# A change to a kernel

A Trainium2 kernel in Tile for eight cores. Each change is traced through the code before it is run; then its result is given, and at the end why.

## The inputs

From the reference program:

~~~python
D_MODEL = 1024
BATCH = 1
SEQ = 512
DEPTH = 1
S5_WIDTH = 512
S5_GROUP = 16
S5_GROUPS = S5_WIDTH // S5_GROUP
S5_STATE = 64
S5_DT_MIN = 1e-3
S5_DT_MAX = 1e-1
DA_HEADS = 4
DA_HEAD_DIM = 64
DA_V_DIM = 2 * DA_HEAD_DIM
DA_QK_WIDTH = DA_HEADS * 2 * DA_HEAD_DIM
DA_V_WIDTH = DA_HEADS * DA_V_DIM
DA_SUBLN_EPS = 1e-5
Q_BLOCK = 128
RW_HEAD = 64
RW_WIDTH = 512
RW_HEADS = RW_WIDTH // RW_HEAD
RW_DECAY_LORA = 32
RW_A_LORA = 32
RW_V_LORA = 32
RW_G_LORA = 96
RW_LN_EPS = 64e-5
RW_SHIFT_WIDTH = 3 * RW_WIDTH + RW_DECAY_LORA + RW_A_LORA + RW_G_LORA
N_BRANCH = 3
BRANCH_WIDTH = 512
IN_S5_END = S5_WIDTH
IN_Q_END = IN_S5_END + DA_QK_WIDTH
IN_K_END = IN_Q_END + DA_QK_WIDTH
IN_V_END = IN_K_END + DA_V_WIDTH
IN_RW_END = IN_V_END + RW_SHIFT_WIDTH
N_IN = IN_RW_END + N_BRANCH * D_MODEL
RW_R_END = RW_WIDTH
RW_K_END = 2 * RW_WIDTH
RW_V_END = 3 * RW_WIDTH
RW_W_END = RW_V_END + RW_DECAY_LORA
RW_A_END = RW_W_END + RW_A_LORA
NORM_EPS = 1e-6
~~~

The reference program's inputs, by name, type and shape, before any split over the cores:

~~~text
x: bfloat16 [1, 512, 1024]
norm1_g: bfloat16 [1, 1024]
w_in: bfloat16 [1, 1024, 6816]
s5_lambda_re: bfloat16 [1, 32, 64]
s5_lambda_im: bfloat16 [1, 32, 64]
s5_log_dt: bfloat16 [1, 32]
s5_b_re: bfloat16 [1, 32, 64, 16]
s5_b_im: bfloat16 [1, 32, 64, 16]
s5_c_re: bfloat16 [1, 32, 16, 64]
s5_c_im: bfloat16 [1, 32, 16, 64]
s5_d: bfloat16 [1, 512]
s5_w_glu: bfloat16 [1, 512, 512]
da_q_gain: bfloat16 [1, 2, 64]
da_k_gain: bfloat16 [1, 2, 64]
da_lambda: bfloat16 [1, 4, 64]
da_subln_g: bfloat16 [1, 128]
rw_mu: bfloat16 [1, 1696]
rw_w0: bfloat16 [1, 512]
rw_w2: bfloat16 [1, 32, 512]
rw_a0: bfloat16 [1, 512]
rw_a2: bfloat16 [1, 32, 512]
rw_g2: bfloat16 [1, 96, 512]
rw_k_k: bfloat16 [1, 512]
rw_k_a: bfloat16 [1, 512]
rw_r_k: bfloat16 [1, 8, 64]
rw_ln_g: bfloat16 [1, 512]
rw_ln_b: bfloat16 [1, 512]
rw_v0: bfloat16 [0, 512]
rw_v1: bfloat16 [0, 512, 32]
rw_v2: bfloat16 [0, 32, 512]
w_branch: bfloat16 [1, 3, 512, 1024]
w_out: bfloat16 [1, 1024, 1024]
norm2_g: bfloat16 [1, 1024]
w_ffn_in: bfloat16 [1, 1024, 5632]
w_ffn_out: bfloat16 [1, 2816, 1024]
~~~

## The kernel

This version passes the check below. Parts that the changes do not touch are left out, as marked.

~~~python
import contextlib
import itertools
import math
import re
import numpy as np
import ml_dtypes
import concourse.bass as bass
from concourse import mybir
BF = mybir.dt.bfloat16
F = mybir.dt.float32
I32 = mybir.dt.int32
AF = mybir.ActivationFunctionType
ALU = mybir.AluOpType
AX = mybir.AxisListType
A8 = ("core_a", "core_b", "hbm")
GROUPS = [list(range(8))]
def input_shard_spec():
    return {
        "s5_lambda_re": (None, A8, None),
        "s5_lambda_im": (None, A8, None),
        "s5_log_dt": (None, A8),
        "s5_b_re": (None, A8, None, None),
# ... lines 23 to 39 left out
def _consts():
    i = np.arange(128)[:, None]
    j = np.arange(128)[None, :]
    same = (i // 64) == (j // 64)
    cols = {}
    cols["ident"] = (i == j)
    cols["blk"] = same
    cols["blkc"] = (i == j) - same / 64.0
    cols["mean128"] = np.full((128, 1), 1 / 128.0)
    cols["pair"] = (i % 64) == (j % 64)
    up = same & (i < j)
    upi = same & (i <= j)
    cols["mask4"] = np.concatenate([up, upi, up, upi], 1)
    for s in (1, 2, 4, 8, 16, 32):
        m = ((i // (2 * s)) == (j // (2 * s))) & ((i // s) % 2 == 1) & ((j // s) % 2 == 0)
        cols["low%d" % s] = m
    cols["up1"] = cols["low1"].T
    cols["blk2"] = (i // 64) == np.arange(2)[None, :]
    rst = np.ones((128, 256))
    rst[:, ::64] = 0.0
    cols["rst"] = rst
    off = {}
    ii = np.arange(128)[:, None]
    for n_ in ("E1",):
        e1 = np.zeros((128, 4, 240))
        for g in range(4):
            for c in range(16):
                e1[16 * g + c, g, 112 + c] = 1
        cols["E1"] = e1.reshape(128, -1)
    rr = np.zeros((128, 8, 112))
    for t in range(8):
        for c in range(16):
            rr[16 * t + c, t, 48 + c] = 1
    cols["RR"] = rr.reshape(128, -1)
    cols["J"] = (ii % 16 == j % 16) & (ii // 16 == 7 - j // 16)
    cols["nv"] = np.broadcast_to(np.concatenate([np.arange(9), 8 * np.arange(1, 65)])[None, :], (128, 73))
    mats = []
    n = 0
    for k, v in cols.items():
        v = np.asarray(v, np.float32)
        off[k] = (n, v.shape[1])
        n += v.shape[1]
        mats.append(v)
    tab = np.concatenate(mats, 1).astype(ml_dtypes.bfloat16)
    kk = np.arange(256)[None, :]
    qi = np.arange(128)[:, None]
    lo_t = np.where(kk <= qi, 0.0, -1e30)
    hi_t = np.where(kk <= 128 + qi, 0.0, -1e30)
    one, zero = np.ones((128, 1)), np.zeros((128, 1))
    am = np.stack([np.concatenate(v, 1) for v in ((lo_t, hi_t, one, zero), (hi_t, lo_t, zero, one))], 0).astype(ml_dtypes.bfloat16)
    return tab, off, am
_ORDER = (
    "R42WR4B5RBRBRB2RB2RBRBR3BRBR6BRBR3BR3BR5B4RBR25WR8BARBRARBR2AR2AR2AR3AWA2B3ARAR3AWA13B4ABAR2BR2ABABARBABABRAB2"
    "RBAB2RB2A10RBAR4ARARBARAR2ABR3BRBARARBRABRABRA33RBAR2AB2A10B10R3B5ARB3RBAB2R2WARABRB2AB3A21RA5RA4WAR3A2RARARAR"
    "B3RB3A2B4RBWB26ABAR4B5AB2RB9R2ARBAWARA2B6RB7AB3R2ABA5R4BR4B15RB9RBRBRB2R12BRARBR5BR7B2R4BRBABRB3ABR7B8RAR4ABAR"
    "BR7BR5BA3RA2BR7ABAR5B3AB24RB11R7B27R2B2R3BABRBA4R3ABR4B2ABR5BRBAR7B9AR5BRBAR7BR6BR11BR5BR27BR5BR6BR5BR2BR4B3RB"
    "R2BRABAR2BRAB2R3BA3R2ABRAR5A3RBR4BRBRBRBRBRBRBRBRBR3BA7B5ARB2A5BAB25A5R2"
)
def _merge(streams, order):
    for key, n in re.findall(r"([A-Z])(\d*)", order):
        for _ in range(int(n or 1)):
            next(streams[key], None)
    for g in streams.values():
        for _ in g:
            pass
def kernel(tc, ins, outs):
    nc = tc.nc
    V, S, PE, P = nc.vector, nc.scalar, nc.tensor, nc.gpsimd
    SP = nc.sync
    tab, off, am = _consts()
    tab_d = nc.inline_tensor(tab, name="ctab")
    am_d = nc.inline_tensor(am, name="amask")
    with (
        tc.sbuf_pool(name="c", bufs=1) as cp,
        tc.sbuf_pool(name="w", bufs=2) as wp,
        tc.psum_pool(name="psr", bufs=4) as pr_,
        tc.psum_pool(name="psb", bufs=1) as pb_,
        tc.psum_pool(name="psa", bufs=3) as pa_,
        contextlib.ExitStack() as es,
    ):
        def T(shape, dt=BF, name=None, tag=None):
            return cp.tile(shape, dt, name=name, tag=tag or name)
        def PS(shape, dt=F):
            return pr_.tile(shape, dt, name="ps", tag="ps")
        def PB(shape, dt=F):
            return pb_.tile(shape, dt, name="pb", tag="pb")
        def PA(shape, dt=F):
            return pa_.tile(shape, dt, name="pa", tag="pa")
        ncol = tab.shape[1]
        ct = T([128, ncol], BF, "ct")
        def C(name, n=None):
            o, w = off[name]
            return ct[:, o:o + (n or w)]
        ctr = itertools.count()
        def rsq(y, x):
            t = T([128, 8], F, "nt%d" % next(ctr))
            n = x.shape[1]
            V.tensor_scalar(out=y.bitcast(I32), in0=x.bitcast(I32), scalar1=-0.5, scalar2=float(0x5F3759DF), op0=ALU.mult, op1=ALU.add)
            yield
            for _ in range(2):
                V.tensor_tensor(out=t[:, 0:n], in0=y, in1=y, op=ALU.mult)
                yield
                V.scalar_tensor_tensor(out=t[:, 0:n], in0=t[:, 0:n], scalar=-0.5, in1=x, op0=ALU.mult, op1=ALU.mult)
                yield
                V.scalar_tensor_tensor(out=y, in0=t[:, 0:n], scalar=1.5, in1=y, op0=ALU.add, op1=ALU.mult)
                yield
        def now(gen):
            for _ in gen:
                pass
        xs = []
        xin = ins["x"][0].rearrange("(t p) d -> t p d", p=128)
        for t in range(4):
            x_t = T([128, 1024], BF, "x%d" % t)
            (SP if t < 2 else S).dma_start(out=x_t[:], in_=xin[t])
            xs.append(x_t)
        S.dma_start(out=ct[:, 0:128], in_=tab_d[:, 0:128])
        pid_pe = PE.partition_id()
        pid = SP.partition_id()
        prg = T([8, 128], BF, "prg")
        S.dma_start(out=prg[:], in_=ins["norm1_g"][0].rearrange("(k p) -> k p", p=128))
# ... lines 160 to 162 left out
        S.dma_start(out=ct[:, off["nv"][0]:], in_=tab_d[:, off["nv"][0]:])
        ldt = T([128, 4], BF, "ldt")
        P.dma_start(out=ldt[:], in_=ins["s5_log_dt"][0:1, :].to_broadcast([128, 4]))
        P.dma_start(out=prB[0:2, :], in_=ins["s5_lambda_re"][0].rearrange("(s g) p -> s (g p)", s=2))
        P.dma_start(out=prB[2:4, :], in_=ins["s5_lambda_im"][0].rearrange("(s g) p -> s (g p)", s=2))
# ... lines 168 to 171 left out
        RW = 2048
        def loadw(name, start, n):
            t_ = T([128, 8, n], BF, name)
            SP.dma_start(out=t_[:], in_=wi[:, :, bass.ds(start, n)] if not isinstance(start, int) else wi[:, :, start:start + n])
            return t_
# ... lines 177 to 181 left out
        xT = T([128, 8, 514], BF, "xT")
        rsB = T([128, 514], F, "rsB")
        Bz = T([128, 2, 2, 240], BF, "Bz")
        Bp = T([128, 4, 2, 64], BF, "Bp")
        Kp = T([128, 4, 2, 64], BF, "Kp")
# ... lines 187 to 189 left out
        def row2(eng, tile_, r, ap):
            eng.dma_start(out=tile_[r:r + 1, :].rearrange("o (d c) -> o d c", d=2), in_=ap.unsqueeze(1).to_broadcast([1, 2, 64]))
        def setrow(tile_, names):
            for i, n in enumerate(names):
                prow[n] = (tile_, i)
# ... lines 195 to 202 left out
        wr = loadw("wr", RW + pid * 64, 64)
        wv = loadw("wv", RW + 1024 + pid * 64, 64)
        SP.dma_start(out=ct[:, 128:off["E1"][0]], in_=tab_d[:, 128:off["E1"][0]])
# ... lines 206 to 212 left out
        P.dma_start(out=prA[4:5, 0:96], in_=mu[0:1, 1600:1696])
# ... lines 214 to 217 left out
        P.dma_start(out=g2w[:], in_=ins["rw_g2"][0])
# ... lines 219 to 221 left out
        SP.dma_start(out=br_[:], in_=ins["s5_b_re"][0].rearrange("(s g) p c -> (g p) s c", s=2))
        SP.dma_start(out=bi_[:], in_=ins["s5_b_im"][0].rearrange("(s g) p c -> (g p) s c", s=2))
# ... lines 224 to 227 left out
        SP.dma_start(out=ct[:, off["E1"][0]:off["nv"][0]], in_=tab_d[:, off["E1"][0]:off["nv"][0]])
# ... lines 229 to 231 left out
        amk = T([128, 514], BF, "amk")
        SP.dma_start(out=amk[:], in_=am_d[bass.ds(par, 1), :, :].rearrange("o p k -> p (o k)"))
        SP.dma_start(out=prC[0:1, :], in_=ins["da_q_gain"][0:1].rearrange("o a b -> o (a b)"))
        SP.dma_start(out=prC[1:2, :], in_=ins["da_k_gain"][0:1].rearrange("o a b -> o (a b)"))
        SP.dma_start(out=prC[2:3, :], in_=ins["da_subln_g"][0:1, :])
        SP.dma_start(out=prC[3:7, :].rearrange("g (q c) -> g q c", q=8), in_=ins["s5_d"][0].rearrange("(g c) -> g c", g=4).unsqueeze(1).to_broadcast([4, 8, 16]))
        lvB = T([128, 4, 64], BF, "lvB")
        SP.dma_start(out=lvB[:].rearrange("p a b -> p (a b)"), in_=ins["da_lambda"].rearrange("o a b -> o (a b)").to_broadcast([128, 256]))
        wglu = T([128, 8, 64], BF, "wglu")
        wbA = T([128, 8, 128], BF, "wbA")
        wbB = T([128, 4, 128], BF, "wbB")
        wbC = T([128, 8, 128], BF, "wbC")
        for h in range(2):
            SP.dma_start(out=wglu[64 * h:64 * h + 64], in_=ins["s5_w_glu"][0].rearrange("(r c) m -> c r m", c=64))
        wg = [loadw("wg%d" % n, 3744 + n * 1024 + pid * 128, 128) for n in range(3)]
        for h in range(2):
            SP.dma_start(out=wbA[64 * h:64 * h + 64], in_=ins["w_branch"][0, 0].rearrange("(r c) m -> c r m", c=64))
            SP.dma_start(out=wbC[64 * h:64 * h + 64], in_=ins["w_branch"][0, 2].rearrange("(r c) m -> c r m", c=64))
        SP.dma_start(out=wbB[:], in_=ins["w_branch"][0, 1].rearrange("(r c) m -> c r m", c=128))
        wo = T([128, 8, 1024], BF, "wo")
        SP.dma_start(out=wo[:], in_=ins["w_out"][0].rearrange("(r c) m -> c r m", c=128))
        xr = T([128, 512], BF, "xr")
        g2B = T([128, 512], BF, "g2B")
        for h in range(2):
            SP.dma_start(out=xr[64 * h:64 * h + 64, :], in_=ins["x"][0, bass.ds(pid * 64, 64), 512 * h:512 * h + 512])
            SP.dma_start(out=g2B[64 * h:64 * h + 64, :], in_=ins["norm2_g"][0:1, 512 * h:512 * h + 512].to_broadcast([64, 512]))
        wfg = T([128, 8, 352], BF, "wfg")
        wfu = T([128, 8, 352], BF, "wfu")
        wfi = ins["w_ffn_in"][0].rearrange("(k p) c -> p k c", p=128)
        SP.dma_start(out=wfg[:], in_=wfi[:, :, bass.ds(pid * 352, 352)])
        SP.dma_start(out=wfu[:], in_=wfi[:, :, bass.ds(pid * 352 + 2816, 352)])
        yga, yaa, yba, yca = (T([128, 8, 256], BF, n) for n in ("yga", "yaa", "yba", "yca"))
        ma = T([128, 8, 64], BF, "ma")
        AG = "R p f -> S p R f"
        def bcast(cc, i, dst, src, **kw):
            n = cc.remote_dma_broadcast_einops(dst, src, remote_sem=cc.sems[i], **kw)
            cc.wait_inc(cc.sems[i], n, acquire=[dst])
        cc1 = es.enter_context(tc.collective(replica_groups=GROUPS, shared_outs=[yga[:], yaa[:], yba[:], yca[:], ma[:]], sems=5))
        ident = C("ident")
        V.memset(kc[:], 0.0)
        S.activation(kc[:, 7:8], kc[:, 6:7], AF.Exp)
        idf = T([128, 128], F, "idf")
        P.tensor_copy(idf[:], ident)
        prf = T([128, 128], F, "prf")
        g1c = T([128, 8], F, "g1c")
        ss = T([128, 4], F, "ss")
        mse = T([128, 4], F, "mse")
        rs1 = T([128, 4], F, "rs1")
        pgc = PS([128, 8], BF)
        PE.transpose(pgc[:], prg[:], ident[0:8, 0:8])
        V.tensor_copy(g1c[:], pgc[:])
        def bcol(dst, col_):
            PE.matmul(dst, col_.to_broadcast([128, 128]), idf[:], start=True, stop=True)
        def gfold(eng, w_ap, n):
            eng.tensor_tensor(out=w_ap, in0=w_ap, in1=g1c[:].unsqueeze(2).to_broadcast([128, 8, n]), op=ALU.mult)
        pcs = {}
        def col(name):
            t_, r = prow[name]
            return pcs[t_][:, r:r + 1]
        def pcol(nm, t_, ps):
            pp = ps([128, 32], BF)
            PE.transpose(pp[:], t_[:], ident[0:32, 0:32])
            pc = T([128, 32], F, "pc" + nm)
            V.tensor_copy(pc[:], pp[:])
            pcs[nm] = pc
            return pc
        def bcol2(dst, c2):
            for c in range(2):
                PE.matmul(dst[64 * c:64 * c + 64], c2[:, c:c + 1].to_broadcast([128, 64]), idf[:], start=True, stop=True)
        whl = T([128, 4, 8, 128], BF, "whl")
        gt = T([128, 3, 512], BF, "gt")
        pcd = T([128, 16], F, "pcd")
        pcA_d = T([128, 16], F, "pcA_d")
        def proj_fold(w, m0, m):
            z = PS([128, 257])
            for k in range(8):
                for h in range(2):
                    PE.matmul(z[64 * h:64 * h + 64, :], w[:, k, m0:m0 + m], xT[:, k, 1 + 256 * h:258 + 256 * h], start=k == 0, stop=k == 7)
                    yield
            return z
        def shift(z, mi, out, h, p=128, sfx=""):
            zs = T([128, 257], F, "zs" + sfx)
            if h is None:
                V.tensor_tensor(out=zs[:], in0=z[:], in1=rsF[:], op=ALU.mult)
                yield
            else:
                V.tensor_tensor(out=zs[0:p], in0=z[0:p], in1=rsB[0:p, 1 + 256 * h:258 + 256 * h], op=ALU.mult)
                yield
            t1 = T([128, 256], F, "sh" + sfx)
            S.activation(t1[0:p, :], zs[0:p, 1:257], AF.Copy, scale=pcA_d[0:p, mi:mi + 1])
            yield
            V.scalar_tensor_tensor(out=out, in0=zs[0:p, 0:256], scalar=pcs["A"][0:p, mi:mi + 1], in1=t1[0:p, :], op0=ALU.mult, op1=ALU.add)
            yield
# ... lines 325 to 329 left out
        def stream_r():
            for t in range(4):
                junk = wp.tile([128, 1024], BF, name="junk")
                pt = PS([128, 8, 128], BF)
                for k in range(8):
                    PE.transpose(pt[:, k, :], xs[t][:, 128 * k:128 * k + 128], ident)
                    yield
                if t % 2 == 0:
                    S.activation(junk[:], xs[t][:], AF.Square, accum_out=ss[:, t:t + 1])
                    yield
                    V.tensor_copy(xT[:, :, 2 + 128 * t:130 + 128 * t], pt[:])
                    yield
                else:
                    V.scalar_tensor_tensor(out=junk[:], in0=xs[t][:], scalar=1.0, in1=xs[t][:], op0=ALU.mult, op1=ALU.mult, accum_out=ss[:, t:t + 1])
                    yield
                    S.copy(xT[:, :, 2 + 128 * t:130 + 128 * t], pt[:])
                    yield
            V.tensor_scalar(out=mse[:], in0=ss[:], scalar1=1.0 / 1024, scalar2=1e-6, op0=ALU.mult, op1=ALU.add)
            yield
            gfold(V, wlo[:, :, 0:64], 64)
            yield
            yield from rsq(rs1[:], mse[:])
            prb = PS([128, 512])
            for t in range(4):
                bcol(prb[:, 128 * t:128 * t + 128], rs1[:, t:t + 1])
                yield
            gfold(V, wk[:], 64)
            yield
            V.tensor_copy(rsF[0:64, 1:257], prb[0:64, 0:256])
            yield
            V.tensor_copy(rsF[64:128, :], prb[64:128, 255:512])
            yield
            S.copy(rsB[:, 2:514], prb[:])
            yield
            zl = yield from proj_fold(wlo, 0, 64)
            zk = yield from proj_fold(wk, 0, 64)
            gfold(V, wr[:], 64)
            yield
            gfold(V, wv[:], 64)
            yield
            zr = yield from proj_fold(wr, 0, 64)
            zv = yield from proj_fold(wv, 0, 64)
            pc = pcol("A", prA, PA)
            yield
            V.tensor_scalar(out=pcA_d[:, 0:5], in0=pc[:, 0:5], scalar1=-1.0, scalar2=1.0, op0=ALU.mult, op1=ALU.add)
            yield
            V.tensor_scalar(out=pcA_d[:, 5:7], in0=pc[:, 5:7], scalar1=0.5, scalar2=None, op0=ALU.mult)
            yield
            V.tensor_scalar(out=pcA_d[:, 7:8], in0=col("k_a"), scalar1=-1.0, scalar2=1.0, op0=ALU.mult, op1=ALU.add)
            yield
            k_ = T([128, 256], BF, "k_")
            lo = T([128, 256], BF, "lo")
            yield from shift(zl, 3, lo[:], None)
            yield from shift(zk, 1, k_[:], None)
            kk2 = wp.tile([128, 256], BF, name="kk2", tag="t5")
            S.activation(kk2[:], k_[:], AF.Square, scale=col("k_k"))
            yield
            pkk = PS([128, 2, 2])
            for j in range(2):
                PE.matmul(pkk[:, j, :], kk2[:, 128 * j:128 * j + 128], C("blk2"), start=True, stop=True)
                yield
            kns = T([128, 8], F, "kns")
            V.tensor_scalar(out=kns[:, 0:4], in0=pkk[:].rearrange("p a b -> p (a b)"), scalar1=1e-24, scalar2=None, op0=ALU.max)
            yield
            yield from rsq(kns[:, 4:8], kns[:, 0:4])
            kn = PS([128, 256])
            for j in range(2):
# ... lines 397 to 400 left out
            yield
            yield from shift(zr, 0, r_[:], None)
            yield from shift(zv, 2, v_[:], None)
            lot = T([128, 256], BF, "lot")
            S.activation(lot[:], lo[:], AF.Tanh)
# ... lines 406 to 436 left out
            PL = T([128, 4], F, "PL")
# ... lines 438 to 441 left out
            AR = T([128, 2, 2, 128], BF, "AR")
# ... lines 443 to 447 left out
            def j2(ap):
                return ap.rearrange("p (j t) -> p j t", j=2)
            def c4(ap):
                return ap.rearrange("p (c t) -> p c t", c=4)
# ... lines 452 to 470 left out
            MB = T([128, 4, 512], BF, "MB")
            Tm = [T([128, 2, 128], BF, "Tm%d" % h) for h in range(2)]
            TT = [T([128, 2, 128], BF, "TT%d" % h) for h in range(2)]
            idb = ident.unsqueeze(1).to_broadcast([128, 2, 128])
            def mk(name):
                return C(name).unsqueeze(1).to_broadcast([128, 2, 128])
# ... lines 477 to 512 left out
            def tk(i):
                return ptk[:, i].rearrange("p j (h c) -> p h j c", h=2)
# ... lines 515 to 530 left out
            for lv in (2, 4, 8, 16, 32):
                for h in range(2):
                    pg = PS([128, 2, 128])
                    for j in range(2):
                        PE.matmul(pg[:, j, :], MB[:, 2 * h + j, 0:128], Tm[h][:, j, :], start=True, stop=True)
                        yield
                    Gm = wp.tile([128, 2, 128], BF, name="Gm%d" % h)
                    V.tensor_tensor(out=Gm[:], in0=pg[:], in1=mk("low%d" % lv), op=ALU.mult)
                    yield
                    pT2 = PS([128, 2, 2, 128])
                    pTT, pT = pT2[:, 0], pT2[:, 1]
                    for j in range(2):
                        PE.matmul(pTT[:, j, :], ident, TT[h][:, j, :], start=True, stop=False)
                        yield
                        PE.matmul(pTT[:, j, :], Gm[:, j, :], TT[h][:, j, :], start=False, stop=True)
                        yield
                        if lv < 32:
                            PE.matmul(pT[:, j, :], TT[h][:, j, :], ident, start=True, stop=False)
                            yield
                            PE.matmul(pT[:, j, :], TT[h][:, j, :], Gm[:, j, :], start=False, stop=True)
                            yield
                    V.tensor_copy(TT[h][:], pTT)
# ... lines 553 to 556 left out
            WU = T([128, 4, 2, 64], BF, "WU")
            for h in range(2):
                pWU = PS([128, 2, 128])
                for j in range(2):
                    b = 2 * h + j
                    PE.matmul(pWU[:, j, :], TT[h][:, j, :], AXt[:, b].rearrange("p a c -> p (a c)"), start=True, stop=True)
                    yield
                V.tensor_copy(WU[:, 2 * h:2 * h + 2].rearrange("p b a c -> p b (a c)"), pWU[:])
                yield
            dg = T([128, 4, 64], BF, "dg")
            for h in range(2):
                hs = slice(64 * h, 64 * h + 64)
                V.tensor_tensor(out=dg[hs], in0=ident[hs, hs].unsqueeze(1).to_broadcast([64, 4, 64]), in1=PL[hs].unsqueeze(2).to_broadcast([64, 4, 64]), op=ALU.mult)
                yield
            QT = T([128, 256], BF, "QT")
            Mt = T([128, 4, 64], BF, "Mt")
            Cs = T([128, 4, 64], F, "Cs")
            Sb = T([128, 4, 64], BF, "Sb")
            pCM = PS([128, 2, 4, 64])
            pMt, pC = pCM[:, 0], pCM[:, 1]
            pQ = PS([128, 256])
            yp = [PS([128, 256]) for h in range(2)]
            for h in range(2):
                hs = slice(64 * h, 64 * h + 64)
                for j in range(2):
                    b = 2 * h + j
                    for c2 in range(2):
                        c = 2 * b + c2
                        if c == 7:
                            continue
                        hd, sl = (c + 1) // 4, (c + 1) % 4
                        PE.matmul(pC[64 * hd:64 * hd + 64, sl, :], Bp[:, b, c2, :], WU[:, b, 1, :], start=True, stop=False)
                        yield
                        PE.matmul(pC[64 * hd:64 * hd + 64, sl, :], Kp[:, b, c2, :], Vt[:, b, :], start=False, stop=True)
                        yield
                    PE.matmul(pMt[hs, 2 * j:2 * j + 2, :], WU[:, b, 0, :], Bp[:, b].rearrange("p a c -> p (a c)"), start=True, stop=True)
                    yield
                for j in range(2):
                    b = 2 * h + j
                    PE.matmul(pQ[hs, 128 * j:128 * j + 128], WU[:, b, 0, :], MB[:, b, 128:256], start=True, stop=True)
                    yield
                for j in range(2):
                    b = 2 * h + j
                    PE.matmul(yp[h][hs, 128 * j:128 * j + 128], WU[:, b, 1, :], MB[:, b, 128:256], start=j == 0, stop=False, skip_group_check=True)
                    yield
                    PE.matmul(yp[h][hs, 128 * j:128 * j + 128], Vt[:, b, :], MB[:, b, 384:512], start=False, stop=False, skip_group_check=True)
                    yield
                V.tensor_tensor(out=Mt[hs], in0=pMt[hs], in1=dg[hs], op=ALU.add)
                yield
                V.tensor_tensor(out=j2(QT[hs]), in0=j2(pQ[hs]), in1=AR[hs, :, 1, :], op=ALU.add)
                yield
            S.copy(Sb[0:64, 1, :], pC[0:64, 1, :])
# ... lines 609 to 613 left out
            for c in range(1, 8):
                h, ci = c // 4, c % 4
                hs = slice(64 * h, 64 * h + 64)
                if c < 7:
                    hd, sl = (c + 1) // 4, (c + 1) % 4
                    ds_ = slice(64 * hd, 64 * hd + 64)
                    pS = PS([128, 64])
                    PE.matmul(pS[ds_, :], Mt[hs, ci, :], Sb[hs, ci, :], start=True, stop=True)
                    yield
                    V.tensor_tensor(out=Sb[ds_, sl, :], in0=pS[ds_, :], in1=Cs[ds_, sl, :], op=ALU.add)
                    yield
                PE.matmul(yp[h][hs, 64 * ci:64 * ci + 64], Sb[hs, ci, :], QT[hs, 64 * ci:64 * ci + 64], start=False, stop=ci == 3, skip_group_check=True)
                yield
            ysb = T([128, 256], BF, "ysb")
# ... lines 628 to 634 left out
            ysq = wp.tile([128, 256], BF, name="ysq", tag="t5")
# ... lines 636 to 662 left out
        def stream_b():
# ... lines 664 to 672 left out
            def s(i):
                return sp[:, :, i]
# ... lines 675 to 721 left out
            E_ = T([128, 2, 2, 9], F, "E_")
# ... lines 723 to 756 left out
            def bv3(i):
                return bw[:, i, :].rearrange("p (s c) -> p s c", s=2)
# ... lines 759 to 775 left out
            CA = T([128, 2, 2, 9, 16], BF, "CA")
            def cprod(dst, n, a, neg):
                sh = [128, 2, n, 16]
                t1 = T([128, 2, 9, 16], F, "cp1")
                t2 = T([128, 2, 9, 16], F, "cp2")
                def e(i):
                    return E_[:, i, :, 0:n].unsqueeze(3).to_broadcast(sh)
                def b(i):
                    return a(i).unsqueeze(2).to_broadcast(sh)
# ... lines 785 to 811 left out
            RR = C("RR").rearrange("p (i m) -> p i m", i=8)
# ... lines 813 to 817 left out
            U = T([128, 4, 64], BF, "U")
# ... lines 819 to 867 left out
            X = T(sh4, BF, "X")
# ... lines 869 to 951 left out
            tg = wp.tile([128, 256], BF, name="tg")
# ... lines 953 to 967 left out
        def stream_a():
# ... lines 969 to 1067 left out
            for j in range(2):
                n = 256 * (j + 1)
                pr = []
                for c in range(2):
# ... lines 1072 to 1082 left out
                    pe_ = wp.tile([128, 512], BF, name="pe%d" % c, tag=("junk", "xn")[c])
# ... lines 1084 to 1094 left out
                for b in range(2 * (j + 1)):
                    PE.transpose(patt[:, 2 * j + b, :], pr[1][:, 128 * b:128 * b + 128], ident)
                    yield
            atT = T([128, 6, 128], BF, "atT")
            V.tensor_copy(atT[:], patt[:])
            yield
            po = PA([128, 256])
            for j in range(2):
                for b in range(2 * (j + 1)):
                    PE.matmul(po[:, 128 * j:128 * j + 128], vt[:, b, :], atT[:, 2 * j + b, :], start=b == 0, stop=b == 2 * j + 1)
                    yield
            osq = T([128, 256], BF, "osq")
            S.activation(osq[:], po[:], AF.Square)
            yield
            pos = PA([128, 2])
            for j in range(2):
                PE.matmul(pos[:, j:j + 1], osq[:, 128 * j:128 * j + 128], C("mean128", 1), start=True, stop=True)
# ... lines 1112 to 1114 left out
            yield
            yield from rsq(os_[:, 2:4], os_[:, 0:2])
            orp = PA([128, 256])
            for j in range(2):
                bcol(orp[:, 128 * j:128 * j + 128], os_[:, 2 + j:3 + j])
# ... lines 1120 to 1125 left out
            yield
            bcast(cc1, 2, yba[:], ob[:], repeat=AG)
            yield
        def stream_w():
            gfold(P, wlo[:, :, 64:160], 96)
            yield
            for i, w_ in enumerate((wkk, wq)):
                P.tensor_tensor(out=whl[:, 2 * i], in0=w_[:], in1=g1c[:].unsqueeze(2).to_broadcast([128, 8, 128]), op=ALU.mult)
                yield
            gfold(P, wvv[:], 128)
            yield
            for n in range(3):
                gfold(P, wg[n][:], 128)
                yield
            P.tensor_copy(prf[:], C("pair"))
            yield
        with tc.manual_schedule(engines={mybir.EngineType.PE, mybir.EngineType.Activation, mybir.EngineType.DVE, mybir.EngineType.Pool}):
            _merge({"R": stream_r(), "B": stream_b(), "A": stream_a(), "W": stream_w()}, _ORDER)
        wfod = ins["w_ffn_out"][0].rearrange("(r q) m -> q r m", q=352)
        shared = ["x0", "x1", "x2", "x3", "Bz", "sX1", "sX2", "wq", "wkk", "wvv", "wlo", "wg0", "wg1", "wg2"]
        wfo = {}
        i = 0
        for t in range(3):
            n = min(128, 352 - 128 * t)
            for q in range(2):
                if t == 0:
                    wt = T([128, 4, 1024], BF, "wfoq%d" % q, tag=("xT", "whl")[q])
                    SP.dma_start(out=wt[0:n], in_=wfod[128 * t:128 * t + n, 4 * q:4 * q + 4])
                    for r in range(4):
                        wfo[t, 4 * q + r] = wt[:, r, :]
                    continue
                rs_ = list(range(4 * q, 4 * q + 4))
                if (t, q) == (2, 1):
                    wt = T([128, 2, 1024], BF, "wfop", tag="MB")
                    SP.dma_start(out=wt[0:n], in_=wfod[128 * t:128 * t + n, 6:8])
                    wfo[t, 6], wfo[t, 7] = wt[:, 0, :], wt[:, 1, :]
                    rs_ = rs_[:2]
                for r in rs_:
                    wt = T([128, 1024], BF, "wfo%d" % i, tag=shared[i])
                    SP.dma_start(out=wt[0:n], in_=wfod[128 * t:128 * t + n, r])
                    wfo[t, r] = wt
                    i += 1
        mg = T([128, 512], F, "mg")
        mgb = T([128, 512], BF, "mgb")
        pB = PS([128, 512])
        for t in range(4):
            for hd in range(4):
                PE.matmul(pB[:, 128 * t:128 * t + 128], wbB[:, hd, :], yba[:, 2 * hd + (0, 1, 1, 0)[t], 128 * (t // 2):128 * (t // 2) + 128], start=hd == 0, stop=hd == 3)
        V.tensor_tensor(out=mg[:], in0=pB[:], in1=gt[:, 1, :], op=ALU.mult)
        for (w_, ya, n, last) in ((wbA, yaa, 0, False), (wbC, yca, 2, True)):
            pr = [PS([128, 256]) for h in range(2)]
            for r in range(8):
                for h in range(2):
                    hs = slice(64 * h, 64 * h + 64)
                    PE.matmul(pr[h][:], w_[hs, r, :], ya[hs, r, :], start=r == 0, stop=r == 7)
            for h in range(2):
                sl = slice(256 * h, 256 * h + 256)
                tm = wp.tile([128, 256], F, name="tm", tag="sh")
                V.tensor_tensor(out=tm[:], in0=pr[h][:], in1=gt[:, n, sl], op=ALU.mult)
                V.tensor_tensor(out=(mgb if last else mg)[:, sl], in0=tm[:], in1=mg[:, sl], op=ALU.add)
        bcast(cc1, 4, ma[:], mgb[:].rearrange("p (s f) -> p s f", s=8), rearrange="R p S f -> S p R f")
        es.close()
        ha = T([128, 8, 512], BF, "ha", tag="hT")
        aat = [T([128, 8, 64], BF, "aa%d" % t) for t in range(3)]
        cc2 = es.enter_context(tc.collective(replica_groups=GROUPS, shared_outs=[ha[:]] + [a[:] for a in aat], sems=5))
        px = PS([128, 512])
        for r in range(8):
            for h in range(2):
                PE.matmul(px[64 * h:64 * h + 64, :], ma[:, r, :], wo[:, r, 512 * h:512 * h + 512], start=r == 0, stop=r == 7)
        x2 = T([128, 512], F, "x2r", tag="gt")
        V.tensor_tensor(out=x2[:], in0=px[:], in1=xr[:], op=ALU.add)
        jk = T([128, 512], BF, "jk", tag="ks2")
        s2 = T([128, 1], F, "s2")
        S.activation(jk[:], x2[:], AF.Square, accum_out=s2[:])
        ps2 = PS([128, 1])
        PE.matmul(ps2[:], prf[:], s2[:], start=True, stop=True)
        r2 = T([128, 1], F, "r2")
        x2m = T([128, 1], F, "x2m")
        V.tensor_scalar(out=x2m[:], in0=ps2[:], scalar1=1.0 / 1024, scalar2=1e-6, op0=ALU.mult, op1=ALU.add)
        now(rsq(r2[:], x2m[:]))
        h2 = T([128, 512], BF, "h2", tag="kT")
        V.scalar_tensor_tensor(out=h2[:], in0=x2[:], scalar=r2[:], in1=g2B[:], op0=ALU.mult, op1=ALU.mult)
        ph2 = PS([128, 4, 128], BF)
        for j in range(4):
            PE.transpose(ph2[:, j, :], h2[:, 128 * j:128 * j + 128], ident)
        h2T = T([128, 4, 128], BF, "h2T")
        V.tensor_copy(h2T[:], ph2[:])
        bcast(cc2, 0, ha[:], h2T[:].rearrange("p j q -> p (j q)"), repeat=AG)
        hav = ha[:].rearrange("p r (j h q) -> p r j h q", j=4, h=2)
        px3 = PS([128, 512])
        aas = []
        for t in range(3):
            n = min(128, 352 - 128 * t)
            pg = PS([128, 512])
            pu_ = PS([128, 512])
            for (w_, dst) in ((wfg, pg), (wfu, pu_)):
                for k in range(8):
                    PE.matmul(dst[0:n, :], w_[:, k, 128 * t:128 * t + n], hav[:, :, k % 4, k // 4, :], start=k == 0, stop=k == 7)
            sl_ = wp.tile([128, 512], F, name="sl", tag="junk")
            S.activation(sl_[0:n, :], pg[0:n, :], AF.Silu)
            aT = T([128, 512], BF, "aT%d" % t, tag=("Bp", "Kp", "AXt")[t])
            if n < 128:
                P.memset(aT[n:128, :], 0.0)
            V.tensor_tensor(out=aT[0:n, :], in0=pu_[0:n, :], in1=sl_[0:n, :], op=ALU.mult)
            aa = aat[t]
            bcast(cc2, 1 + t, aa[:], aT[:].rearrange("p (s f) -> p s f", s=8), rearrange="R p S f -> S p R f")
            aas.append((aa, n))
        for t in range(3):
            aa, n = aas[t]
            for r in range(8):
                for h in range(2):
                    PE.matmul(px3[64 * h:64 * h + 64, :], aa[0:n, r, :], wfo[t, r][0:n, 512 * h:512 * h + 512], start=t == 0 and r == 0, stop=t == 2 and r == 7)
        of = T([128, 512], BF, "of", tag="ks2")
        V.tensor_tensor(out=of[:], in0=px3[:], in1=x2[:], op=ALU.add)
        oa = ha
        bcast(cc2, 4, oa[:], of[:], repeat=AG)
        for h in range(2):
            SP.dma_start(out=outs[0][0, :, 512 * h:512 * h + 512].rearrange("(r q) f -> q r f", r=8), in_=oa[64 * h:64 * h + 64])
~~~

## The check

Each version is built for the chip and then run in the instruction-level simulator with its race detector on. The run must end, and the outputs must be finite and agree with the reference within bounds. A version can fail by a data race, a semaphore race, a deadlock, NaN or inf, wrong values, a read of memory that it has not written, or a refusal by the build. The simulator fills memory that was never written with NaN and refuses most reads of bytes that still belong to an earlier tile. Tile gives a tile its slot at its first write; tiles of one tag take their slots in the order in which the code first writes them, while other ready work may be reordered; a deadlock over slots is found when the kernel is built.

## Change 1, to the kernel above

~~~diff
--- before.py
+++ after.py
@@ -89,19 +89,18 @@
     am = np.stack([np.concatenate(v, 1) for v in ((lo_t, hi_t, one, zero), (hi_t, lo_t, zero, one))], 0).astype(ml_dtypes.bfloat16)
     return tab, off, am
 _ORDER = (
-    "R42WR4B5RBRBRB2RB2RBRBR3BRBR6BRBR3BR3BR5B4RBR25WR8BARBRARBR2AR2AR2AR3AWA2B3ARAR3AWA13B4ABAR2BR2ABABARBABABRAB2"
-    "RBAB2RB2A10RBAR4ARARBARAR2ABR3BRBARARBRABRABRA33RBAR2AB2A10B10R3B5ARB3RBAB2R2WARABRB2AB3A21RA5RA4WAR3A2RARARAR"
-    "B3RB3A2B4RBWB26ABAR4B5AB2RB9R2ARBAWARA2B6RB7AB3R2ABA5R4BR4B15RB9RBRBRB2R12BRARBR5BR7B2R4BRBABRB3ABR7B8RAR4ABAR"
-    "BR7BR5BA3RA2BR7ABAR5B3AB24RB11R7B27R2B2R3BABRBA4R3ABR4B2ABR5BRBAR7B9AR5BRBAR7BR6BR11BR5BR27BR5BR6BR5BR2BR4B3RB"
-    "R2BRABAR2BRAB2R3BA3R2ABRAR5A3RBR4BRBRBRBRBRBRBRBRBR3BA7B5ARB2A5BAB25A5R2"
+    "F4R15B2R5WR13BR15BRB3F17R5BR7BR3BR7B2R4BR5BR3BR3WRBR7ABR20B2R28WR2A4F6RBRAR2B2RAR2ARA2BA6RA2BABA2RB2F13R2ARB2A"
+    "BAR2BRB3ARBARARB4ABABAB4R3B2AB5ARABABRBRABRBA3RAB2ARB2A2B2RB2ARAB2ABA2RBR6ARBRABR2BRB2RB2R3BR2BRBRBR2BRBRB2R4B"
+    "RBR4BR2ABRBRBR2BAR2BR2BR2B3RBR2AB6ARB2RBR7BRB2RB13RBRBR6B4ABRB3RB4RB4RBRB13RB2ABR6BR5BRB10RB14R3BR2BR3AR2BR2B2"
+    "R2B3R2BAF9R3ARBARB6R3B4RBAB2ABRBARARARBRARBAR2ABR2ARA2R2ARABA6WRBAR7A2R2AR2BRBA3BABR2ABRBRARBRAR2B3AB9R2AWB3RA"
+    "B5ARB4RABRB2AB3R2B6AB5RB3AB6RB6R2WB4RAR4BABRB5RBRBR4AB10RABA2BA2R2A3RA2RA2R2A3R4A3R3WRA2RA3BARA4RA5RABA4B3ABAR"
+    "4ARB2RABA4R6A3R2BA2BA5R2BR2BAR3ARB2A2RA2RBARA2B2RA3R2A2BA3RABA2R2BABRBA2BR3AB3ABABR2ABABRA2BRBRBRABAB4R4BR6BRB"
+    "4A3B2AB3ABA2B2ARABARWRBABRA4B3A2RA2R2AB3RBA2"
 )
 def _merge(streams, order):
     for key, n in re.findall(r"([A-Z])(\d*)", order):
         for _ in range(int(n or 1)):
             next(streams[key], None)
-    for g in streams.values():
-        for _ in g:
-            pass
 def kernel(tc, ins, outs):
     nc = tc.nc
     V, S, PE, P = nc.vector, nc.scalar, nc.tensor, nc.gpsimd
@@ -112,13 +111,24 @@
     with (
         tc.sbuf_pool(name="c", bufs=1) as cp,
         tc.sbuf_pool(name="w", bufs=2) as wp,
-        tc.psum_pool(name="psr", bufs=4) as pr_,
-        tc.psum_pool(name="psb", bufs=1) as pb_,
-        tc.psum_pool(name="psa", bufs=3) as pa_,
+        tc.psum_pool(name="psr", bufs=3) as pr_,
+        tc.psum_pool(name="psb", bufs=2) as pb_,
+        tc.psum_pool(name="psa", bufs=2) as pa_,
+        tc.psum_pool(name="psf", bufs=1) as pf_,
         contextlib.ExitStack() as es,
     ):
         def T(shape, dt=BF, name=None, tag=None):
             return cp.tile(shape, dt, name=name, tag=tag or name)
+        fz = T([128, 2], BF, "fz")
+        V.memset(fz[:], 0.0)
+        pf = pf_.tile([128, 512], F, name="pf")
+        def warm(n, cols):
+            for _ in range(n):
+                PE.matmul(pf[:, 0:cols], fz[:, 0:1].to_broadcast([128, 128]), fz[:, 0:1].to_broadcast([128, cols]), start=True, stop=True)
+        def warmer():
+            while True:
+                yield
+                warm(1, 256)
         def PS(shape, dt=F):
             return pr_.tile(shape, dt, name="ps", tag="ps")
         def PB(shape, dt=F):
@@ -277,6 +287,7 @@
         ss = T([128, 4], F, "ss")
         mse = T([128, 4], F, "mse")
         rs1 = T([128, 4], F, "rs1")
+        warm(10, 512)
         pgc = PS([128, 8], BF)
         PE.transpose(pgc[:], prg[:], ident[0:8, 0:8])
         V.tensor_copy(g1c[:], pgc[:])
@@ -363,12 +374,6 @@
             yield
             zl = yield from proj_fold(wlo, 0, 64)
             zk = yield from proj_fold(wk, 0, 64)
-            gfold(V, wr[:], 64)
-            yield
-            gfold(V, wv[:], 64)
-            yield
-            zr = yield from proj_fold(wr, 0, 64)
-            zv = yield from proj_fold(wv, 0, 64)
             pc = pcol("A", prA, PA)
             yield
             V.tensor_scalar(out=pcA_d[:, 0:5], in0=pc[:, 0:5], scalar1=-1.0, scalar2=1.0, op0=ALU.mult, op1=ALU.add)
@@ -380,7 +385,13 @@
             k_ = T([128, 256], BF, "k_")
             lo = T([128, 256], BF, "lo")
             yield from shift(zl, 3, lo[:], None)
+            gfold(V, wr[:], 64)
+            yield
+            zr = yield from proj_fold(wr, 0, 64)
             yield from shift(zk, 1, k_[:], None)
+            gfold(V, wv[:], 64)
+            yield
+            zv = yield from proj_fold(wv, 0, 64)
             kk2 = wp.tile([128, 256], BF, name="kk2", tag="t5")
             S.activation(kk2[:], k_[:], AF.Square, scale=col("k_k"))
             yield
@@ -1140,7 +1151,7 @@
             P.tensor_copy(prf[:], C("pair"))
             yield
         with tc.manual_schedule(engines={mybir.EngineType.PE, mybir.EngineType.Activation, mybir.EngineType.DVE, mybir.EngineType.Pool}):
-            _merge({"R": stream_r(), "B": stream_b(), "A": stream_a(), "W": stream_w()}, _ORDER)
+            _merge({"R": stream_r(), "B": stream_b(), "A": stream_a(), "W": stream_w(), "F": warmer()}, _ORDER)
         wfod = ins["w_ffn_out"][0].rearrange("(r q) m -> q r m", q=352)
         shared = ["x0", "x1", "x2", "x3", "Bz", "sX1", "sX2", "wq", "wkk", "wvv", "wlo", "wg0", "wg1", "wg2"]
         wfo = {}
@@ -1165,79 +1176,86 @@
                     SP.dma_start(out=wt[0:n], in_=wfod[128 * t:128 * t + n, r])
                     wfo[t, r] = wt
                     i += 1
-        mg = T([128, 512], F, "mg")
-        mgb = T([128, 512], BF, "mgb")
-        pB = PS([128, 512])
-        for t in range(4):
-            for hd in range(4):
-                PE.matmul(pB[:, 128 * t:128 * t + 128], wbB[:, hd, :], yba[:, 2 * hd + (0, 1, 1, 0)[t], 128 * (t // 2):128 * (t // 2) + 128], start=hd == 0, stop=hd == 3)
-        V.tensor_tensor(out=mg[:], in0=pB[:], in1=gt[:, 1, :], op=ALU.mult)
-        for (w_, ya, n, last) in ((wbA, yaa, 0, False), (wbC, yca, 2, True)):
-            pr = [PS([128, 256]) for h in range(2)]
+        with tc.manual_schedule(engines={mybir.EngineType.PE}):
+            mg = T([128, 512], F, "mg")
+            mgb = T([128, 512], BF, "mgb")
+            pB = PS([128, 512])
+            for t in range(4):
+                for hd in range(4):
+                    PE.matmul(pB[:, 128 * t:128 * t + 128], wbB[:, hd, :], yba[:, 2 * hd + (0, 1, 1, 0)[t], 128 * (t // 2):128 * (t // 2) + 128], start=hd == 0, stop=hd == 3)
+            V.tensor_tensor(out=mg[:], in0=pB[:], in1=gt[:, 1, :], op=ALU.mult)
+            for (w_, ya, n, last, pool) in ((wbA, yaa, 0, False, PA), (wbC, yca, 2, True, PB)):
+                pr = [pool([128, 256]) for h in range(2)]
+                for r in range(8):
+                    for h in range(2):
+                        hs = slice(64 * h, 64 * h + 64)
+                        PE.matmul(pr[h][:], w_[hs, r, :], ya[hs, r, :], start=r == 0, stop=r == 7)
+                for h in range(2):
+                    sl = slice(256 * h, 256 * h + 256)
+                    tm = wp.tile([128, 256], F, name="tm", tag="sh")
+                    V.tensor_tensor(out=tm[:], in0=pr[h][:], in1=gt[:, n, sl], op=ALU.mult)
+                    V.tensor_tensor(out=(mgb if last else mg)[:, sl], in0=tm[:], in1=mg[:, sl], op=ALU.add)
+            bcast(cc1, 4, ma[:], mgb[:].rearrange("p (s f) -> p s f", s=8), rearrange="R p S f -> S p R f")
+            es.close()
+            ha = T([128, 8, 512], BF, "ha", tag="hT")
+            aat = [T([128, 8, 64], BF, "aa%d" % t) for t in range(3)]
+            cc2 = es.enter_context(tc.collective(replica_groups=GROUPS, shared_outs=[ha[:]] + [a[:] for a in aat], sems=5))
+            warm(5, 512)
+            px = PS([128, 512])
             for r in range(8):
                 for h in range(2):
-                    hs = slice(64 * h, 64 * h + 64)
-                    PE.matmul(pr[h][:], w_[hs, r, :], ya[hs, r, :], start=r == 0, stop=r == 7)
+                    PE.matmul(px[64 * h:64 * h + 64, :], ma[:, r, :], wo[:, r, 512 * h:512 * h + 512], start=r == 0, stop=r == 7)
+            x2 = T([128, 512], F, "x2r", tag="gt")
+            V.tensor_tensor(out=x2[:], in0=px[:], in1=xr[:], op=ALU.add)
+            jk = T([128, 512], BF, "jk", tag="ks2")
+            s2 = T([128, 1], F, "s2")
+            S.activation(jk[:], x2[:], AF.Square, accum_out=s2[:])
+            warm(5, 512)
+            ps2 = PS([128, 1])
+            PE.matmul(ps2[:], prf[:], s2[:], start=True, stop=True)
+            r2 = T([128, 1], F, "r2")
+            x2m = T([128, 1], F, "x2m")
+            V.tensor_scalar(out=x2m[:], in0=ps2[:], scalar1=1.0 / 1024, scalar2=1e-6, op0=ALU.mult, op1=ALU.add)
+            now(rsq(r2[:], x2m[:]))
+            h2 = T([128, 512], BF, "h2", tag="kT")
+            V.scalar_tensor_tensor(out=h2[:], in0=x2[:], scalar=r2[:], in1=g2B[:], op0=ALU.mult, op1=ALU.mult)
+            warm(7, 512)
+            ph2 = PS([128, 4, 128], BF)
+            for j in range(4):
+                PE.transpose(ph2[:, j, :], h2[:, 128 * j:128 * j + 128], ident)
+            h2T = T([128, 4, 128], BF, "h2T")
+            V.tensor_copy(h2T[:], ph2[:])
+            bcast(cc2, 0, ha[:], h2T[:].rearrange("p j q -> p (j q)"), repeat=AG)
+            warm(8, 512)
+            hav = ha[:].rearrange("p r (j h q) -> p r j h q", j=4, h=2)
+            px3 = PS([128, 512])
+            aas = []
+            for t in range(3):
+                n = min(128, 352 - 128 * t)
+                pg = PA([128, 512])
+                pu_ = PB([128, 512])
+                for (w_, dst) in ((wfg, pg), (wfu, pu_)):
+                    for k in range(8):
+                        PE.matmul(dst[0:n, :], w_[:, k, 128 * t:128 * t + n], hav[:, :, k % 4, k // 4, :], start=k == 0, stop=k == 7)
+                sl_ = wp.tile([128, 512], F, name="sl", tag="junk")
+                S.activation(sl_[0:n, :], pg[0:n, :], AF.Silu)
+                aT = T([128, 512], BF, "aT%d" % t, tag=("Bp", "Kp", "AXt")[t])
+                if n < 128:
+                    P.memset(aT[n:128, :], 0.0)
+                V.tensor_tensor(out=aT[0:n, :], in0=pu_[0:n, :], in1=sl_[0:n, :], op=ALU.mult)
+                aa = aat[t]
+                bcast(cc2, 1 + t, aa[:], aT[:].rearrange("p (s f) -> p s f", s=8), rearrange="R p S f -> S p R f")
+                aas.append((aa, n))
+            for t in range(3):
+                aa, n = aas[t]
+                if t:
+                    warm(4, 512)
+                for r in range(8):
+                    for h in range(2):
+                        PE.matmul(px3[64 * h:64 * h + 64, :], aa[0:n, r, :], wfo[t, r][0:n, 512 * h:512 * h + 512], start=t == 0 and r == 0, stop=t == 2 and r == 7)
+            of = T([128, 512], BF, "of", tag="ks2")
+            V.tensor_tensor(out=of[:], in0=px3[:], in1=x2[:], op=ALU.add)
+            oa = ha
+            bcast(cc2, 4, oa[:], of[:], repeat=AG)
             for h in range(2):
-                sl = slice(256 * h, 256 * h + 256)
-                tm = wp.tile([128, 256], F, name="tm", tag="sh")
-                V.tensor_tensor(out=tm[:], in0=pr[h][:], in1=gt[:, n, sl], op=ALU.mult)
-                V.tensor_tensor(out=(mgb if last else mg)[:, sl], in0=tm[:], in1=mg[:, sl], op=ALU.add)
-        bcast(cc1, 4, ma[:], mgb[:].rearrange("p (s f) -> p s f", s=8), rearrange="R p S f -> S p R f")
-        es.close()
-        ha = T([128, 8, 512], BF, "ha", tag="hT")
-        aat = [T([128, 8, 64], BF, "aa%d" % t) for t in range(3)]
-        cc2 = es.enter_context(tc.collective(replica_groups=GROUPS, shared_outs=[ha[:]] + [a[:] for a in aat], sems=5))
-        px = PS([128, 512])
-        for r in range(8):
-            for h in range(2):
-                PE.matmul(px[64 * h:64 * h + 64, :], ma[:, r, :], wo[:, r, 512 * h:512 * h + 512], start=r == 0, stop=r == 7)
-        x2 = T([128, 512], F, "x2r", tag="gt")
-        V.tensor_tensor(out=x2[:], in0=px[:], in1=xr[:], op=ALU.add)
-        jk = T([128, 512], BF, "jk", tag="ks2")
-        s2 = T([128, 1], F, "s2")
-        S.activation(jk[:], x2[:], AF.Square, accum_out=s2[:])
-        ps2 = PS([128, 1])
-        PE.matmul(ps2[:], prf[:], s2[:], start=True, stop=True)
-        r2 = T([128, 1], F, "r2")
-        x2m = T([128, 1], F, "x2m")
-        V.tensor_scalar(out=x2m[:], in0=ps2[:], scalar1=1.0 / 1024, scalar2=1e-6, op0=ALU.mult, op1=ALU.add)
-        now(rsq(r2[:], x2m[:]))
-        h2 = T([128, 512], BF, "h2", tag="kT")
-        V.scalar_tensor_tensor(out=h2[:], in0=x2[:], scalar=r2[:], in1=g2B[:], op0=ALU.mult, op1=ALU.mult)
-        ph2 = PS([128, 4, 128], BF)
-        for j in range(4):
-            PE.transpose(ph2[:, j, :], h2[:, 128 * j:128 * j + 128], ident)
-        h2T = T([128, 4, 128], BF, "h2T")
-        V.tensor_copy(h2T[:], ph2[:])
-        bcast(cc2, 0, ha[:], h2T[:].rearrange("p j q -> p (j q)"), repeat=AG)
-        hav = ha[:].rearrange("p r (j h q) -> p r j h q", j=4, h=2)
-        px3 = PS([128, 512])
-        aas = []
-        for t in range(3):
-            n = min(128, 352 - 128 * t)
-            pg = PS([128, 512])
-            pu_ = PS([128, 512])
-            for (w_, dst) in ((wfg, pg), (wfu, pu_)):
-                for k in range(8):
-                    PE.matmul(dst[0:n, :], w_[:, k, 128 * t:128 * t + n], hav[:, :, k % 4, k // 4, :], start=k == 0, stop=k == 7)
-            sl_ = wp.tile([128, 512], F, name="sl", tag="junk")
-            S.activation(sl_[0:n, :], pg[0:n, :], AF.Silu)
-            aT = T([128, 512], BF, "aT%d" % t, tag=("Bp", "Kp", "AXt")[t])
-            if n < 128:
-                P.memset(aT[n:128, :], 0.0)
-            V.tensor_tensor(out=aT[0:n, :], in0=pu_[0:n, :], in1=sl_[0:n, :], op=ALU.mult)
-            aa = aat[t]
-            bcast(cc2, 1 + t, aa[:], aT[:].rearrange("p (s f) -> p s f", s=8), rearrange="R p S f -> S p R f")
-            aas.append((aa, n))
-        for t in range(3):
-            aa, n = aas[t]
-            for r in range(8):
-                for h in range(2):
-                    PE.matmul(px3[64 * h:64 * h + 64, :], aa[0:n, r, :], wfo[t, r][0:n, 512 * h:512 * h + 512], start=t == 0 and r == 0, stop=t == 2 and r == 7)
-        of = T([128, 512], BF, "of", tag="ks2")
-        V.tensor_tensor(out=of[:], in0=px3[:], in1=x2[:], op=ALU.add)
-        oa = ha
-        bcast(cc2, 4, oa[:], of[:], repeat=AG)
-        for h in range(2):
-            SP.dma_start(out=outs[0][0, :, 512 * h:512 * h + 512].rearrange("(r q) f -> q r f", r=8), in_=oa[64 * h:64 * h + 64])
+                SP.dma_start(out=outs[0][0, :, 512 * h:512 * h + 512].rearrange("(r q) f -> q r f", r=8), in_=oa[64 * h:64 * h + 64])
~~~

### Trace

**1. The hunks in order.**
- `_ORDER` is new and gains a key `F`.
- `_merge` loses the loop that ran every stream to its end.
- Pools: `psr` goes 4→3, `psb` 1→2, `psa` 3→2, and `psf` is new with one buffer.
- `fz` [128,2] bf16, `pf` [128,512] fp32, `warm` and `warmer` are new. `warm(10, 512)` is issued before `pgc`.
- In `stream_r`, the folds of `wr` and `wv` and the projections `zr` and `zv` move down between the shifts.
- `_merge` gets `"F": warmer()`.
- The tail sits under a PE-only `manual_schedule`. `pr` comes from PA then PB, `pg` from PA, `pu_` from PB, and more `warm` calls are added.

**2. Does the shorter `_merge` leave a stream unfinished?** Without the final loop, only the tokens advance the streams, so a short count would cut work off. Token counts, with digits that run over a string's end joined (`BAR`+`4A` is R4, `BRB`+`4A3` is B4):
- Old R by string: 130, 42, 71, 144, 36 = 423. New R: 157, 45, 70, 51, 44, 48, 8 = 423.
- Old B: 43, 43, 122, 105, 51 = 364. New B: 29, 56, 103, 47, 72, 39 with the joined B4, 18 = 364.
- Old A: 32, 107, 23, 18, 30 = 210. New A: 23, 26, 7, 36, 48, 48, 22 = 210.
- W: 8 and 8.

`stream_w` yields 1+2+1+3+1 = 8 times, which confirms that W is exact. The moved lines in `stream_r` keep their number of yields. `stream_a` and `stream_w` end on a `yield` with nothing behind it, so the last `next` has already issued the last instruction. R and B end in left-out lines. Their totals equal the old ones, whose W count was exact, so a shortage would need the old string to have been short for R or B alone. No printed line shows that.

**3. Does `warmer` end?** It is `while True`, and the old drain loop would never have returned. That loop is gone. F tokens are 4+17+6+13+9 = 49. The first `next` stops at the `yield` before any `warm`, so 48 matmuls are issued. The trace is finite.

**4. Operands of `warm`.** `V.memset(fz[:], 0.0)` writes both columns before the first matmul. The stationary operand is `fz[:, 0:1].to_broadcast([128, 128])`, the form `bcol` uses. The moving operand is a zero-step read of 256 or 512 columns, both bf16. The output `pf[:, 0:cols]` is at most 512 fp32, one bank. `start=True` each time means no old sum is read, and the product is 0. Nobody reads `pf`, and all its writes are full-array on one engine, so there is no row-tile or cross-engine collision.

**5. PSUM space.** 3+2+2+1 = 8 banks, exactly the eight that the Trainium skill's PSUM page gives. `fz` adds a tiny SBUF tile, so no total is needed.

**6. PS with three slots, first part of R.** `zl` and `zk` hold two. `pp` goes to PA. `shift(zl...)` reads `zl` before `zr` starts, so at most three are live. `shift(zk...)` comes before `zv`, leaving `zr` and `zv`. `pkk` makes three. Its last read, `V.tensor_scalar(out=kns[:, 0:4]...)`, is before `kn`, so `kn` can take `pkk`'s bank while `zr` and `zv` wait. This needs slots to come from a free pool, not in rotation. The old code needs that too: with four slots, `pS` of c=3 would rotate onto `yp[0]`, which is still accumulating. Free slots are used, so this closes.

**7. Operands of the moved lines.** `shift(zl, 3, ...)` needs `pcA_d[:, 3:4]` and `pcs["A"]`, both set before it. The fold of `wr` precedes `zr` and that of `wv` precedes `zv`. The one-buffer tiles `zs` and `sh` are finished by each shift before the next shift writes them.

**8. `pCM`, `pQ`, `yp[0]`, `yp[1]`: four tiles, three slots.** At h=0 the first writes take pCM, pQ and yp[0]. `yp[1]` is first written at h=1, after the h=1 matmuls into pC, pMt and pQ. It must wait until some bank is released. `pCM` is read still later by `S.copy(Sb...)`. `pQ` has its last reader in the DVE add into `QT[hs]` at h=1. That add needs only PE work issued before `yp[1]`, plus the `Mt` add ahead of it on DVE, which needs `pMt`, also earlier. Within R there is no cycle, and PE merely stalls.

Across streams a cycle would need a B or A instruction on DVE, traced before the `QT` add, that depends on a PE instruction traced after `yp[1]`'s first matmul. The window is four matmul steps and two DVE steps. Its place in the string depends on left-out lines, so this stays open as a risk. In the c loop only yp[0] and yp[1] are held, so each `pS` has one free slot.

**9. PA with two slots.** R borrows one for `pcol("A", prA, PA)`. R's steps before it are 40+2+7+4+1+3+32 = 89. In the new string the first A token follows R number 94, so A holds none by then. In the attention part, `patt` stays live over both j while scores may pass through PA one by one. Later `po`, `pos` and `orp` are three PA tiles. `po` is read by `osq`, and `pos` is apparently read before `rsq`. `orp` can then take the slot of `pos`, even if `po` is still held. The score lines are left out.

**10. Gain folds against their use.** A use traced before its fold would read an unfolded weight and give wrong values. `whl[:, 0]` and `whl[:, 2]` are W2 and W3, and W3 comes by R 142, with only one A step before it. The fold of `wvv` (W4) now comes after A step 78, where it was after 11. Its readers in `stream_a` are left out. The fold of `wlo[:, :, 64:160]` is W1, after R 20. The `wg` folds come late, and their readers are left out as well. `prf` is written by W8 and read only in the tail.

**11. The tail under PE program order.** `pB` uses PS, `wbA` two PA, `wbC` two PB, and each set fits. For t=0,1,2 `pg` cycles two PA slots and `pu_` two PB slots. The third pair waits for Silu and the multiply of t=0, which need only earlier matmuls. `px3` is first written after all three, in PS. PE waits for `yba`, `yaa`, `yca`, `ma`, `ha` and `aa`, and every send's producer precedes the wait in PE order. No core can therefore wait on a later step of its own.

`es.close()` now lies inside the manual block, and `cc2` is entered there and left with the outer `with`. Sends, waits and `acquire` are unchanged. The filler touches neither shared tiles nor semaphores.

**12. Weighing.** The counts 423/364/210/8 show that the new string advances each stream as far as the old one. That answers the most dangerous edit. The riskiest new access is the first write of `yp[1]` with three banks. It is closed within R by `V.tensor_tensor(out=j2(QT[hs]), in0=j2(pQ[hs]), ...)`, which frees `pQ` from earlier PE work only. What remains is a slot deadlock across streams, or a fold traced after its use, both in left-out lines. The forecast is a pass, with deadlock as the first alternative.

Verdict before the run: it passes the check (chance of passing: 72 in 100).

### Result

The version deadlocked.

~~~text
concourse.bass_interp.DeadlockException: Deadlock detected!
Tile wfoq0_1586 (needed by I-1587, InstDMACopy from kernel.py::1164) is waiting for a slot of tag 'xT' of pool 'c' (bufs=1); all of that tag's slots are held by xT_144.
Tile wfo11_1612 (needed by I-1613, InstDMACopy from kernel.py::1176) is waiting for a slot of tag 'wg0' of pool 'c' (bufs=1); all of that tag's slots are held by wg0_217.
Tile wfop_1614 (needed by I-1615, InstDMACopy from kernel.py::1171) is waiting for a slot of tag 'MB' of pool 'c' (bufs=1); all of that tag's slots are held by MB_702.
Tile wfo12_1616 (needed by I-1617, InstDMACopy from kernel.py::1176) is waiting for a slot of tag 'wg1' of pool 'c' (bufs=1); all of that tag's slots are held by wg1_219.
Tile wfo13_1618 (needed by I-1619, InstDMACopy from kernel.py::1176) is waiting for a slot of tag 'wg2' of pool 'c' (bufs=1); all of that tag's slots are held by wg2_221.
Tile ps_1278 (needed by I-1370, InstMatmult from kernel.py::611) is waiting for a slot of tag 'ps' (without tag= or offset=, a tile's tag is its name) of pool 'psr' (bufs=3); all of that tag's slots are held by ps_1275, ps_1276, ps_1277.
If the tiles on a line above must be live at the same time, raise bufs= for their tag or give some of them another tag.
Core 0, ins I-1371, InstMatmult from kernel.py::1086 deadlocked waiting for instruction I-1370, InstMatmult from kernel.py::611 to start in instruction I-1371
Core 0, ins I-1372, InstMatmult from kernel.py::1086 deadlocked waiting for instruction I-1371, InstMatmult from kernel.py::1086 to start in instruction I-1372
Core 0, ins I-1373, InstMatmult from kernel.py::1088 deadlocked waiting for instruction I-1372, InstMatmult from kernel.py::1086 to start in instruction I-1373
Core 0, ins I-1374, InstMatmult from kernel.py::613 deadlocked waiting for instruction I-1370, InstMatmult from kernel.py::611 to start in instruction I-1374
[cut]
~~~

## Trying a fix

Step 8's open risk: `ps_1278`, `yp[1]`, needed by I-1370 on line 611, finds `bufs=3` held by `ps_1275` to `ps_1277`, `pCM`, `pQ` and `yp[0]`. I-1371 queues behind it; the message is cut before the blocked reader. The half-bank `yp[1]` can share `pQ`'s bank.

~~~diff
--- before.py
+++ after.py
@@ -586,6 +586,7 @@
             pCM = PS([128, 2, 4, 64])
             pMt, pC = pCM[:, 0], pCM[:, 1]
-            pQ = PS([128, 256])
-            yp = [PS([128, 256]) for h in range(2)]
+            pQY = PS([128, 2, 256])
+            pQ = pQY[:, 0]
+            yp = [PS([128, 256]), pQY[:, 1]]
             for h in range(2):
                 hs = slice(64 * h, 64 * h + 64)
~~~

Two times 256 fp32 fill one bank, so I-1370 needs no fourth slot. The last `pQ` write precedes `yp[1]`'s only start, which clears bits and keeps data; no later start touches the bank. `yp[0]` stays apart, so different row tiles gain no shared bank. The QT add now waits only for earlier matmuls. Risks are unread users of `yp[1]`, a second slot cycle in PA, and a fold traced after its use. Chance of passing: 77 in 100.

The patched version passed the check.

The run confirms that with `yp[1]` in `pQ`'s bank the three `psr` slots suffice under this `_ORDER`, and that the left-out readers of `yp[1]` take the new view; it was not run on a chip. The patch cures the fault and keeps all of change 1. It gives up one overlap: the h=1 add into `QT[hs]` now also waits for the four `yp[1]` matmuls traced before it, since both touch one bank.

## Why change 1 failed

The rule is that a tile takes its slot at its first write, and under a fixed engine order everything queued behind that write waits with it. When no slot is free, the write is safe only if the last use of some tile that holds a slot needs nothing queued behind that write, in any stream. The section on the check gives the slot rule; the lifetimes come from the code. Before the change `bufs=4` let all four tiles hold a slot at once. Which instruction of another stream closes the circle is not shown; likely it is DVE work placed before the `QT[hs]` add.

On a chip. The build stops while the instructions are being ordered, so no program exists and nothing reaches a chip.

The trace in hindsight. Step 8 reached the right place and count and named the cross-stream cycle as open. Its sentence "Within R there is no cycle, and PE merely stalls" looks at R alone, and its second half is false: PE never got past that matmul. `_merge` places `stream_a` and `stream_b` work into the same fixed PE and DVE orders. Step 12 rested on the access being closed within R and gave 72.

The printed code already showed the danger: the new `_ORDER` mixes A and B tokens densely through R's later part, and the stalled matmul comes before the DVE read that it waits for. Step 6's argument that slots come free out of rotation does not help, since none is free.

The other alternative of step 12, a fold traced after its use, did not occur: the patched version has the same `_ORDER` and passed. The token counts of step 2, and R 94 in step 9 and R 142 in step 10, hold.

To carry over. When a change lowers `bufs` of a pool, or moves work in a fixed interleaving of several streams, count the tiles live at once. If the count exceeds `bufs`, check that for one of the tiles that hold a slot the last use depends on nothing queued behind the waiting write in any stream.
